# A change to a kernel

A Trainium2 kernel in raw Bass. Each change is traced through the code before it is run; then its result is given, and at the end why.

## The inputs

From the reference program:

~~~python
D_MODEL = 1024
BATCH = 1
SEQ = 2048
DEPTH = 1
CTX_LEN = 256
GRID_W = 64
D_MIX = D_MODEL
CHUNK = 128
EPS = 1e-6
RET_HEADS = 4
RET_WIDTH = D_MIX // 2
RET_DK = RET_WIDTH // RET_HEADS
RET_DV = RET_WIDTH // RET_HEADS
ROPE_BASE = 10000.0
SSD_WIDTH = D_MIX - RET_WIDTH
SSD_HEADDIM = 64
SSD_HEADS = SSD_WIDTH // SSD_HEADDIM
SSD_GROUPS = 2
SSD_HPG = SSD_HEADS // SSD_GROUPS
SSD_STATE = 128
SSD_CONV = 5
SSD_CONV_CH = SSD_WIDTH + 2 * SSD_GROUPS * SSD_STATE
D_PROJ = 4 * RET_WIDTH + SSD_WIDTH + SSD_CONV_CH + 2 * SSD_HEADS
MOE_GROUPS = 4
EXPERTS_PER_GROUP = 8
N_EXPERTS = MOE_GROUPS * EXPERTS_PER_GROUP
TOP_K = 2
D_EXPERT = D_MODEL // 2
MOE_BLOCK = 128
kernel_name = "hybrid_retention_ssd_hmoe_prefix_dit"
~~~

The reference program's inputs, by name, type and shape:

~~~text
x: float32 [1, 2048, 1024]
c: float32 [1, 1024]
ctx: float32 [1, 256, 1024]
c_ctx: float32 [1024]
w_mod: float32 [1, 1024, 6144]
b_mod: float32 [1, 6144]
norm_pre_mix: float32 [1, 1024]
norm_post_mix: float32 [1, 1024]
norm_pre_ffn: float32 [1, 1024]
norm_post_ffn: float32 [1, 1024]
w_in: float32 [1, 1024, 3600]
w_out: float32 [1, 1024, 1024]
ret_decay_f: float32 [1, 4]
ret_decay_b: float32 [1, 4]
ret_gn_w: float32 [1, 512]
ssd_conv_w: float32 [1, 5, 1024]
ssd_conv_b: float32 [1, 1024]
ssd_dt_bias_f: float32 [1, 8]
ssd_dt_bias_b: float32 [1, 8]
ssd_a_log_f: float32 [1, 8]
ssd_a_log_b: float32 [1, 8]
ssd_d: float32 [1, 8]
ssd_norm_w: float32 [1, 512]
moe_w_rg: float32 [1, 1024, 4]
moe_b_rg: float32 [1, 4]
moe_w_re: float32 [1, 4, 1024, 8]
moe_b_re: float32 [1, 4, 8]
moe_w_gate: float32 [1, 32, 1024, 512]
moe_w_up: float32 [1, 32, 1024, 512]
moe_w_down: float32 [1, 32, 512, 1024]
~~~

## The kernel

This version passes the check below. Parts that the changes do not touch are left out, as marked.

~~~python
import math
from contextlib import ExitStack
import numpy as np
import concourse.bass as bass
from concourse import mybir
F32 = mybir.dt.float32
I32 = mybir.dt.int32
F32R = mybir.dt.float32r
U32 = mybir.dt.uint32
ALU = mybir.AluOpType
ACT = mybir.ActivationFunctionType
AX = mybir.AxisListType.X
P = 128
D = 1024
KD = D // P
SEQ = 2048
# ... lines 17 to 19 left out
NL = SEQ // P
# ... lines 21 to 31 left out
NE = 32
DE = 512
STRIDE = SEQ
SKIP = 1 << 20
IDS = 3
# ... lines 37 to 41 left out
    def __init__(self, sem, per=1, credit=0):
        self.sem, self.per, self.credit = sem, per, credit
    def at(self, turn, n=None):
        return turn * self.per + (self.credit + (self.per if n is None else n))
class Landing:
    def __init__(self, sems, dmas=1, credit=0):
        self.sems, self.dmas, self.credit = sems, dmas, credit
    def sem(self, slot):
        return self.sems[slot]
    def at(self, use):
        return use * (16 * self.dmas) + (16 * self.dmas + self.credit)
class Kit:
# ... lines 54 to 60 left out
    def counter(self, name, per=1, credit=0):
        return Counter(self.semaphore(name), per, credit)
    def landing(self, name, slots=1, dmas=1, credit=0):
        return Landing([self.semaphore(f"{name}{s}") for s in range(slots)], dmas, credit)
# ... lines 65 to 68 left out
    def sb(self, name, shape, dt=F32, stack=None, side="left"):
        return (stack or self.keep).enter_context(self.nc.sbuf_tensor(name, shape, dt, side=side))
    def at(self, name, shape, offset, dt=F32):
        return self.nc.alloc_sbuf_tensor_at(name, shape, dt, offset=offset)
    def places(self, offset):
        taken = [-(-offset // 32) * 32]
# ... lines 75 to 113 left out
        "spare": kit.sb("spare_row", [P, 1], I32, side="right"),
# ... lines 115 to 117 left out
        "e_raw": kit.sb("e_w_whole", [P, 3, THIRD]),
# ... lines 119 to 123 left out
def tile_of(dram, t, lo=None, hi=None):
# ... lines 125 to 131 left out
def front(nc, kit, io, g, dram):
# ... lines 133 to 171 left out
    with ExitStack() as st:
        wh, wl = g["w_high"], g["w_low"]
# ... lines 174 to 235 left out
        row = kit.counter("mod_row")
# ... lines 237 to 245 left out
        x_in = kit.landing("x_in", 2)
# ... lines 247 to 261 left out
        whs = kit.counter("w_high_ready")
        wls = kit.counter("w_low_ready")
# ... lines 264 to 270 left out
        hTl = kit.counter("hT_low_ready", 2)
# ... lines 272 to 281 left out
        part = kit.counter("mod_part_sum")
# ... lines 283 to 305 left out
        def _(sp):
# ... lines 307 to 478 left out
        def _(pool):
# ... lines 480 to 494 left out
        def _(act):
# ... lines 496 to 518 left out
            def high(n):
                act.wait_ge(w_in.sem(n % 2), w_in.at(n // 2))
                nc.scalar.activation(piece(n)[1], piece(n)[0], ACT.Copy).then_inc(whs.sem, 1)
# ... lines 522 to 536 left out
            def high_first(n):
                c, ks = FIRST[n]
                act.wait_ge(first_in.sem(n % RING), first_in.at(n // RING))
                nc.scalar.activation(wh[:, PLACE[c], ks], w_first[:, n % RING], ACT.Copy).then_inc(fhs.sem, 1)
            def modulate_half(half):
# ... lines 542 to 552 left out
                nc.scalar.activation(hh[:, 0, ks, 0:P], hraw[:, ks], ACT.Copy).then_inc((hTh if half else hh0).sem, 1)
# ... lines 554 to 601 left out
            def take(t, b):
                o = b
                is_ready(act, 1, t, o)
                if t:
                    act.wait_ge(shifted.sem, shifted.at(t - 1, b + 1))
                else:
                    act.wait_ge(padded.sem, padded.at(0))
                    act.wait_ge(dtt.sem, dtt.at(0))
                    act.wait_ge(conv_in.sem(0), conv_in.at(0))
                nc.scalar.activation(chb[:, 2 * b:2 * b + 2, 4:4 + 2 * P], acc[:, o].rearrange("p (a b) -> p a b", a=2), ACT.Copy).then_inc(eact[1].sem, 1)
                act.wait_ge(eact[1].sem, LEFT[1][t, o])
                if t:
                    act.wait_ge(u_out.sem(b), u_out.at(t - 1))
                for c in (2 * b, 2 * b + 1):
                    nc.scalar.activation(v[:, c], chb[:, c, 0:OUT], ACT.Identity, bias=cb[:, c:c + 1], scale=cw[:, 0, c:c + 1]).then_inc(firsts.sem, 1)
# ... lines 617 to 655 left out
        def _(pe):
# ... lines 657 to 676 left out
            def products(p, s, o):
                c, j = OUTS[p][o]
                bank = acc[:, o % NB]
                if c in LAST:
                    pe.wait_ge(wls.sem, LAST[c])
# ... lines 682 to 708 left out
            def turn_mod(i):
                pe.wait_ge(row.sem, row.at(i))
# ... lines 711 to 742 left out
            for t in range(NGR):
                if t:
                    pe.wait_ge(hTl.sem, hTl.at(t))
                for o, (c, j) in enumerate(OUTS[0]):
                    if o in made(0, t):
                        if t == 0:
                            pe.wait_ge(hTl.sem, hTl.at(0, 2 if c == "dt" else j + 1))
# ... lines 750 to 767 left out
            def mod_sum(n):
                pe.wait_ge(part.sem, (n + 1) * KD)
# ... lines 770 to 789 left out
        def _(dve):
# ... lines 791 to 794 left out
            def low_h(t, j):
# ... lines 796 to 799 left out
                V.tensor_tensor(to, hraw[:], high_.bitcast(F32), ALU.subtract).then_inc(hTl.sem, 1)
            def low(n):
                whole, high_, low_ = piece(n)
                dve.wait_ge(whs.sem, n + 1)
                V.tensor_tensor(low_, whole, high_.bitcast(F32), ALU.subtract).then_inc(wls.sem, 1)
# ... lines 805 to 828 left out
            def low_first(n):
                c, ks = FIRST[n]
                dve.wait_ge(fhs.sem, n + 1)
                V.tensor_tensor(wl[:, PLACE[c], ks], w_first[:, n % RING], wh[:, PLACE[c], ks].bitcast(F32), ALU.subtract).then_inc(fls.sem, 1)
            def row_sums(n):
                i = BY_DVE[n]
                for k in range(KD):
                    if k % 4 == 0:
                        dve.wait_ge(wm_in.sem(2 * i + k // 4), wm_in.at(0))
                    for c in range(2):
                        part, scale, to = wm[i][:, k, 2 * P:4 * P], g["csil"][:, c, k:k + 1], msums[:, n, c]
                        if k == 0:
                            V.tensor_scalar(to, part, scale, None, ALU.mult).then_inc(by_rows.sem, 1)
                        else:
                            dve.wait_ge(by_rows.sem, by_rows.at(n, 2 * (k - 1) + c + 1))
                            V.scalar_tensor_tensor(out=to, in0=part, scalar=scale, in1=to, op0=ALU.mult, op1=ALU.add).then_inc(by_rows.sem, 1)
            def leave_row(i):
                dve.wait_ge(row_acc.sem, row_acc.at(i))
                V.tensor_copy(rows[:, i, 0:WIDE[i]], acc[:, i, 0:WIDE[i]]).then_inc(row.sem, 1)
            def columns(half):
# ... lines 849 to 851 left out
                for a in range(2):
                    V.tensor_tensor(g["cols"][:, a, ks], sums[:, a], bncol[:, a, ks, None].to_broadcast([P, 4, 2]), ALU.add).then_inc(cols.sem, 1)
                to = g["cols"][:, 1, ks]
                dve.wait_ge(cols.sem, cols.at(half, 2))
                V.scalar_tensor_tensor(out=to, in0=to, scalar=1.0, in1=bncol[:, 2, ks, None].to_broadcast([P, 4, 2]), op0=ALU.add, op1=ALU.mult).then_inc(cols.sem, 1)
            def low_half(half):
# ... lines 858 to 863 left out
                if half:
                    m.then_inc(hTl.sem, 1)
            dve.wait_ge(csilu.sem, csilu.at(0))
            for n in range(2):
                V.tensor_copy(both[:, :, n * 64:(n + 1) * 64], g["csil"][:, n, :, None].to_broadcast([P, KD, 64])).then_inc(spread.sem, 1)
# ... lines 869 to 918 left out
            def part_sum(m):
# ... lines 920 to 922 left out
                if k == 0:
                    if m:
                        dve.wait_ge(part.sem, m)
# ... lines 926 to 932 left out
                    V.tensor_scalar(to, raw[:, m % 2], scale, None, ALU.mult).then_inc(part.sem, 1)
                else:
                    dve.wait_ge(part.sem, m)
                    V.scalar_tensor_tensor(out=to, in0=raw[:, m % 2], scalar=scale, in1=to, op0=ALU.mult, op1=ALU.add).then_inc(part.sem, 1)
# ... lines 937 to 1022 left out
def states(nc, kit, io, g, dram):
    TURNS = NT + NCT
    with ExitStack() as st:
# ... lines 1026 to 1030 left out
        sb = kit.sb("s_sb", [P, 2, 2, 512], stack=st)
# ... lines 1032 to 1057 left out
        def _(sp):
            def load(t, ring, use, s, tile, back, state, stored):
# ... lines 1060 to 1064 left out
                sp.dma_start(uc[:, n], dram["u"][0:6, :, bass.ds(tile * P + u_start(tile), P)].rearrange("c p t -> p c t")).then_inc(u_in.sem(n), 16)
            turns(sp, load)
        @block.gpsimd
        def _(pool):
            pool.sem_inc(kds.sem, kds.credit)
# ... lines 1070 to 1082 left out
        def _(pe):
            pe.sem_inc(turned.sem, turned.credit)
            pe.sem_inc(ups.sem, ups.credit)
# ... lines 1086 to 1106 left out
        def _(act):
            act.sem_inc(bts.sem, bts.credit)
            def body(t, ring, use, s, tile, back, state, stored):
                act.wait_ge(turned.sem, turned.at(t, 2))
                act.wait_ge(ups.sem, ups.at(t - 2))
                nc.scalar.activation(bt[:, s], bT[:, s, 0:SG * P], ACT.Copy).then_inc(bts.sem, 1)
                if stored:
                    act.wait_ge(news.sem, news.at(t - 1))
                    act.dma_start(tile_of(dram["sb"], tile), state[:, s].rearrange("p a b -> p (a b)")).then_inc(s_out.sem(s), 16)
# ... lines 1116 to 1119 left out
        def _(dve):
            dve.sem_inc(xws.sem, xws.credit)
            dve.sem_inc(news.sem, news.credit)
# ... lines 1123 to 1139 left out
def mixing(nc, kit, io, g, dram):
    with ExitStack() as st:
# ... lines 1142 to 1145 left out
        sb = kit.sb("m_sb", [P, 2, 2, 512], stack=st)
# ... lines 1147 to 1173 left out
        y_out = kit.landing("m_y_out", 2, credit=16)
# ... lines 1175 to 1180 left out
        prod = kit.counter("m_products", 3, credit=3)
# ... lines 1182 to 1222 left out
        def _(sp):
            for s in range(2):
                sp.sem_inc(y_out.sem(s), y_out.credit)
# ... lines 1226 to 1237 left out
            def issue_u(s, tile):
                sp.dma_start(uc[:, s], dram["u"][:, :, bass.ds(tile * P + LATENT_AT, P)].rearrange("c p t -> p c t")).then_inc(u_in.sem(s), 16)
                sp.dma_start(sb[:, s].rearrange("p a b -> p (a b)"), tile_of(dram["sb"], tile)).then_inc(sb_in.sem(s), 16)
# ... lines 1241 to 1248 left out
            sp.dma_start(g["mod"][:].rearrange("p a b -> p (a b)"), dram["mod"].to_broadcast([P, 4 * D])).then_inc(mod_in.sem(0), 16)
# ... lines 1250 to 1252 left out
            def clear(n):
                rows = dram["ys"][n * P:(n + 1) * P, :].rearrange("p (h d) -> p h d", h=2)
                sp.dma_start(rows, zero[:].unsqueeze(1).to_broadcast([P, 2, D // 2])).then_inc(ys_init.sem(0), 16)
# ... lines 1256 to 1262 left out
            for s in range(2):
                sp.dma_start(g["r_x"][:, s], tile_of(io["x"].rearrange("o (t p) d -> (o t) p d", p=P), s)).then_inc(first_in.sem(0), 16)
                sp.wait_ge(y_out.sem(s), y_out.at(0))
# ... lines 1266 to 1268 left out
        def _(pool):
            nc.gpsimd.memset(zero[:], 0.0).then_inc(zeroed.sem, 1)
            for x in (davs, kds, dec, ssd_gated, ret_gated):
                pool.sem_inc(x.sem, x.credit)
            def spread(t, d):
                pool.wait_ge(prod.sem, prod.at(t - 1))
                nc.gpsimd.tensor_tensor(by(dav[:, d], SH), g["tri"][:, 2 * d].unsqueeze(1).to_broadcast([P, SH, P]),
                                        heads(tile_row(g["dd"], t + NCT, 2 + d), P), ALU.mult).then_inc(davs.sem, 1)
            def body(t, use, s):
# ... lines 1278 to 1287 left out
                if there(t):
                    pool.wait_ge(yrs.sem, yrs.at(t, 2))
                    pool.wait_ge(y_out.sem(s), y_out.at(use - 1))
# ... lines 1291 to 1303 left out
        def _(pe):
            for x in (turned, prod, yret, yssd, upr, ups):
                pe.sem_inc(x.sem, x.credit)
# ... lines 1307 to 1316 left out
            def body(t, use, s):
# ... lines 1318 to 1359 left out
                if there(t + 1):
# ... lines 1361 to 1366 left out
                    m.then_inc(prod.sem, 1)
# ... lines 1368 to 1370 left out
                    m.then_inc(prod.sem, 1)
# ... lines 1372 to 1376 left out
                    m.then_inc(prod.sem, 1)
            turns(pe, body)
        @block.scalar
        def _(act):
            for x in (left, exps, ssq, yrs, yssdn):
                act.sem_inc(x.sem, x.credit)
# ... lines 1383 to 1389 left out
            def body(t, use, s):
                if there(t + 1):
                    steps(t + 1)
                    act.wait_ge(turned.sem, turned.at(t + 1, 2))
                    act.wait_ge(prod.sem, prod.at(t, 1))
                    nc.scalar.activation(qk[:, 1], bank[:, 3], ACT.Copy).then_inc(left.sem, 1)
                    act.wait_ge(qdec.sem, qdec.at(t + 1))
                    nc.scalar.activation(qk[:, 0], bank[:, 2], ACT.Copy).then_inc(left.sem, 1)
# ... lines 1398 to 1404 left out
                if there(t + 1):
                    act.wait_ge(turned.sem, turned.at(t + 1, 3))
                    act.wait_ge(yssd.sem, yssd.at(t))
                    nc.scalar.activation(xs[:], bank[:, 2], ACT.Copy).then_inc(left.sem, 1)
                    act.wait_ge(turned.sem, turned.at(t + 1, 4))
                    act.wait_ge(ups.sem, ups.at(t))
                    nc.scalar.activation(bt[:], bank[:, 3, 0:SG * P], ACT.Copy).then_inc(left.sem, 1)
# ... lines 1412 to 1414 left out
                if there(t + 1):
                    act.wait_ge(prod.sem, prod.at(t + 1))
                    nc.scalar.activation(L[:].rearrange("p h n -> p (h n)"), bank[:, 5:7].rearrange("p a b -> p (a b)"), ACT.Exp).then_inc(exps.sem, 1)
                if there(t):
                    act.wait_ge(rstd.sem, rstd.at(t, 2))
                    act.wait_ge(y_out.sem(s), y_out.at(use - 1))
                    nc.scalar.activation(yc[:, s, 512:D], t1[:], ACT.Copy, scale=rs[:, 5:6]).then_inc(yssdn.sem, 1)
                    act.wait_ge(ret_gated.sem, ret_gated.at(t))
                    act.wait_ge(yssdn.sem, yssdn.at(t))
                    act.dma_start(tile_of(dram["y"], t + NCT), yc[:, s]).then_inc(y_out.sem(s), 16)
                    if s:
                        act.wait_ge(w_out_in.sem(0), w_out_in.at(0))
                        act.wait_ge(wn_whole.sem, wn_whole.at(0))
                        row = g["w_out"][:, bass.ds(use, 1), :].rearrange("p o f -> p (o f)")
                        nc.scalar.activation(row, row, ACT.Copy, scale=g["wn"][:, bass.ds(use, 1)]).then_inc(w_scaled.sem, 1)
            turns(act, body)
            for s in range(2):
                act.wait_ge(y_out.sem(s), y_out.at(NL // 2 - 1))
        @block.vector
        def _(dve):
            for x in (qdec, xws, sTs, gate, news, ysum):
                dve.sem_inc(x.sem, x.credit)
# ... lines 1437 to 1441 left out
            def body(t, use, s):
                if there(t):
                    tile = t + NCT
                    dve.wait_ge(spreads.sem, spreads.at(t))
                    dve.wait_ge(prod.sem, prod.at(t, 2))
                    nc.vector.tensor_tensor(G[:].rearrange("p (c r) n -> p c r n", c=SG), G[:].rearrange("p (c r) n -> p c r n", c=SG),
                                            bank[:, 7, 0:SG * P].rearrange("p (c n) -> p c n", c=SG).unsqueeze(2).to_broadcast([P, SG, SH // SG, P]), ALU.mult).then_inc(gate.sem, 1)
# ... lines 1449 to 1482 left out
                if there(t + 1):
# ... lines 1484 to 1487 left out
                    dve.wait_ge(prod.sem, prod.at(t + 1, 1))
                    nc.vector.tensor_tensor(sT[:], bank[:, 4], g["DT"][:].rearrange("p h n -> p (h n)"), ALU.mult).then_inc(sTs.sem, 1)
            turns(dve, body)
def residual(nc, kit, io, g, dram):
    with ExitStack() as st:
        w = g["w_out"]
        kit.fill("r_fill_first", 2048, st)
        wh = kit.sb("r_w_high", [P, KD, D], F32R, stack=st)
        wl = kit.sb("r_w_low", [P, KD, D], F32R, stack=st)
        wr = kit.sb("r_wr", [P, KD, NG + NE], stack=st)
        br = kit.sb("r_br", [P, NG + NE], stack=st)
        y, x = g["r_y"], g["r_x"]
        kit.fill("r_fill", 512, st)
        yT = kit.sb("r_yT", [P, 2, 2, KD, P], F32R, stack=st)
        hT = kit.sb("r_hT", [P, 2, KD, P], stack=st)
        sq = kit.sb("r_sq", [P, D], stack=st)
        ss = kit.sb("r_ss", [P, 4], stack=st)
# ... lines 1505 to 1510 stand in the diff
        pr = kit.ps("r_pr", [P, 512], st)
        iota = kit.sb("o_iota", [P, EPG], stack=st)
        first = kit.sb("o_first_slot", [P, NE], stack=st)
        row = kit.sb("o_row", [P, NL], I32, stack=st)
        token = kit.sb("o_token", [P, NL, 2, IDS], I32, stack=st)
        none = kit.sb("o_none", [P, NE * STRIDE // P // 4, IDS], I32, stack=st)
        spare = kit.sb("o_one_up", [P, P], stack=st)
# ... lines 1518 to 1529 left out
        oh = kit.sb("o_oh", [P, 2, 2, NE], stack=st)
        both = kit.sb("o_both", [P, 2, NE], stack=st)
        summed = kit.sb("o_summed", [P, NE], stack=st)
# ... lines 1533 to 1536 left out
        dn = kit.sb("o_dn", [P, 1], stack=st)
        rank = kit.sb("o_rank", [P, NE], stack=st)
        wr2 = kit.sb("o_wr2", [P, 2, NE], stack=st)
        sl = kit.sb("o_sl", [P, 2], stack=st)
        nb = kit.sb("o_nb", [1, NE], I32, stack=st)
# ... lines 1542 to 1550 stand in the diff
        ranked = kit.counter("o_ranked")
        counted = kit.counter("o_counted")
        NA, NB, RANK_READ = 15, 8, 5
        def chosen_at(r, k):
            return r * NA + max(r - 1, 0) * NB + k
        def placed_at(r, k):
            return min(r + 2, NL) * NA + r * NB + k
        w_l = kit.landing("r_w_in", dmas=NG + 3)
        y_in = kit.landing("r_y_in", 2)
        x_in = kit.landing("r_x_in", 2)
        x1_out = kit.landing("r_x1_out", 2, credit=16)
        h2_out = kit.landing("r_h2_out", 2, credit=16)
        whs = kit.counter("r_w_high_ready")
        wls = kit.counter("r_w_low_ready")
# ... lines 1565 to 1567 left out
        prod = kit.counter("r_product")
# ... lines 1569 to 1589 left out
        def _(sp):
            for s in range(2):
                sp.sem_inc(x1_out.sem(s), 16)
                sp.sem_inc(h2_out.sem(s), 16)
            def load_y(t, use, s):
                sp.dma_start(y[:, s], tile_of(dram["y"], t + NCT)).then_inc(y_in.sem(s), 16)
            def load_x(t, use, s):
                sp.dma_start(x[:, s], tile_of(io["x"].rearrange("o (t p) d -> (o t) p d", p=P), t)).then_inc(x_in.sem(s), 16)
            for s in range(2):
                sp.sem_inc(y_in.sem(s), 16)
                sp.sem_inc(x_in.sem(s), 16)
            sp.dma_start(spare[:], io["rel"][:, 2, :]).then_inc(spare_in.sem(0), 16)
            sp.dma_start(iota[:], io["iota8"]).then_inc(o_in.sem(0), 16)
            sp.dma_start(row[:], io["tokens"]).then_inc(o_in.sem(0), 16)
# ... lines 1604 to 1607 left out
            sp.dma_start(br[:, 0:NG], io["moe_b_rg"].to_broadcast([P, NG])).then_inc(one, 16)
            sp.dma_start(br[:, NG:NG + NE], io["moe_b_re"].rearrange("o g e -> o (g e)").to_broadcast([P, NE])).then_inc(one, 16)
            for t in range(2, NL):
# ... lines 1611 to 1614 left out
                if 3 <= t < 9:
                    if t == 3:
                        sp.wait_ge(wls.sem, wls.at(KD - 1))
                    third, n = divmod(t - 3, 2)
                    load_sixth(sp, io, g["e_raw"], 0, third, n, g["e_w_in"].sem(third))
        @block.gpsimd
        def _(pool):
            nc.gpsimd.memset(none[:, :, 0], SKIP).then_inc(zeroed.sem, 1)
            nc.gpsimd.memset(none[:, :, 2], 0).then_inc(zeroed.sem, 1)
            for s in range(2):
                nc.gpsimd.memset(l8[:, s], -3.0e38).then_inc(zeroed.sem, 1)
            nc.gpsimd.memset(summed[:], 0.0).then_inc(zeroed.sem, 1)
            pool.wait_ge(zeroed.sem, zeroed.at(0))
# ... lines 1628 to 1635 stand in the diff
            nc.gpsimd.tensor_scalar(g["spare"][:], row[:, 0:1], SEQ, None, ALU.add).then_inc(ruled.sem, 1)
            for k in range(2):
                nc.gpsimd.tensor_scalar(token[:, :, k, 0], row[:], 0, None, ALU.add).then_inc(ruled.sem, 1)
                nc.gpsimd.tensor_scalar(token[:, :, k, 1], row[:], 0, None, ALU.add).then_inc(ruled.sem, 1)
            def body(t, use, s):
# ... lines 1641 to 1643 left out
                if there(t - 4):
                    r = t - 4
                    if r == 0:
                        pool.wait_ge(ids_init.sem(0), ids_init.at(0))
                        pool.wait_ge(ruled.sem, ruled.at(0))
                    pool.wait_ge(step.sem, placed_at(r, NB))
                    for k in range(2):
                        pool.indirect_dma_start(dram["ids"], bass.IndirectOffsetOnAxis(ap=g["slots"][:, k, r:r + 1], axis=0), token[:, r, k], None).then_inc(ids_out.sem(0), 16)
                if there(t):
                    pool.wait_ge(ssq_y.sem, ssq_y.at(t))
# ... lines 1654 to 1659 stand in the diff
                pe.sem_inc(x_.sem, x_.credit)
            ident = g["ident"][:, :]
            def body(t, use, s):
                if there(t + 1):
                    pe.wait_ge(y_in.sem(1 - s), y_in.at(use + s))
# ... lines 1665 to 1671 left out
                if there(t):
# ... lines 1673 to 1676 left out
                    for k in range(KD):
                        pe.wait_ge(wls.sem, wls.at(k))
                        for part, with_ in ((0, wh), (0, wl), (1, wh)):
                            for n in range(2):
                                m = nc.tensor.matmul(py[:, s, n], yT[:, s, part, k], with_[:, k, n * 512:(n + 1) * 512], start=(k == 0 and part == 0 and with_ is wh),
                                                     stop=(k == KD - 1 and part == 1))
                    m.then_inc(prod.sem, 1)
                if there(t - 1):
# ... lines 1685 to 1689 left out
                    for k in range(KD):
                        m = nc.tensor.transpose(pT[:, k], h2[:, 1 - s, k * P:(k + 1) * P], ident)
                    m.then_inc(hTt.sem, 1)
                if there(t - 2):
# ... lines 1694 to 1696 left out
                    for k in range(KD):
                        m = nc.tensor.matmul(pl[:, 0:NG + NE], hT[:, s, k], wr[:, k], start=(k == 0), stop=(k == KD - 1))
                    m.then_inc(lgp.sem, 1)
                if there(t - 3):
# ... lines 1701 to 1706 left out
                    nc.tensor.matmul(pr[:, 0:NE], g["tri"][:, 3], both[:, r % 2], start=True, stop=False)
                    nc.tensor.matmul(pr[:, 0:NE], g["tri"][:, 4], summed[:], start=False, stop=True).then_inc(ranked.sem, 1)
                    if r == NL - 1:
                        nc.tensor.matmul(pr[:, NE:2 * NE], g["tri"][:, 4], both[:, r % 2], start=True, stop=False)
                        nc.tensor.matmul(pr[:, NE:2 * NE], g["tri"][:, 4], summed[:], start=False, stop=True).then_inc(counted.sem, 1)
            turns(pe, body)
        @block.scalar
        def _(act):
            def body(t, use, s):
                if there(t - 1):
# ... lines 1717 to 1722 stand in the diff
                        act.wait_ge(prod.sem, prod.at(t - 1))
                    nc.scalar.activation(yT[:, 1 - s, 0], pT[:], ACT.Copy).then_inc(yTh.sem, 1)
                if isinstance(t, int) and t == -1:
                    for k in range(KD):
                        nc.scalar.activation(wh[:, k], w[:, k], ACT.Copy).then_inc(whs.sem, 1)
                if there(t):
                    act.wait_ge(prod.sem, prod.at(t))
# ... lines 1730 to 1733 left out
                if there(t - 1):
                    act.wait_ge(hTt.sem, hTt.at(t - 1))
                    act.wait_ge(lgp.sem, lgp.at(t - 3)) if there(t - 3) else None
                    nc.scalar.activation(hT[:, 1 - s], pT[:], ACT.Copy).then_inc(hTs.sem, 1)
                    act.dma_start(tile_of(dram["h2"].rearrange("(t p) d -> t p d", p=P), t - 1), h2[:, 1 - s]).then_inc(h2_out.sem(1 - s), 16)
# ... lines 1739 to 1746 left out
            for s in range(2):
                act.wait_ge(x1_out.sem(s), x1_out.at(NL // 2 - 1))
                act.wait_ge(h2_out.sem(s), h2_out.at(NL // 2 - 1))
        @block.vector
        def _(dve):
            dve.sem_inc(lgs.sem, lgs.credit)
# ... lines 1753 to 1758 left out
            def choose_group(r):
# ... lines 1760 to 1768 left out
                V.tensor_tensor(le[:].rearrange("p a b -> p (a b)"), pl[:, NG:NG + NE], br[:, NG:NG + NE], ALU.add).then_inc(lgs.sem, 1)
# ... lines 1770 to 1791 left out
            def place(r):
# ... lines 1793 to 1808 left out
                if r == NL - 1:
                    link(V.tensor_scalar(nb[:], pr[0:1, NE:2 * NE], 1.0, float(P - 1), ALU.max, ALU.add))
                    link(V.tensor_single_scalar(g["blocks"][:], nb[:], 7, ALU.arith_shift_right))
            def body(t, use, s):
                if there(t + 1):
                    dve.wait_ge(yTh.sem, yTh.at(t + 1))
                    nc.vector.tensor_tensor(yT[:, 1 - s, 1], pT[:], yT[:, 1 - s, 0].bitcast(F32), ALU.subtract).then_inc(yTl.sem, 1)
                if isinstance(t, int) and t == -1:
                    for k in range(KD):
                        dve.wait_ge(whs.sem, whs.at(k))
                        nc.vector.tensor_tensor(wl[:, k], w[:, k], wh[:, k].bitcast(F32), ALU.subtract).then_inc(wls.sem, 1)
                if there(t - 1):
                    dve.wait_ge(rstd_x.sem, rstd_x.at(t - 1))
                    dve.wait_ge(h2_out.sem(1 - s), h2_out.at(use + (s - 2)))
                    dve.wait_ge(hTt.sem, hTt.at(t - 3)) if there(t - 3) else None
                    nc.vector.scalar_tensor_tensor(out=h2[:, 1 - s], in0=x1[:, 1 - s], scalar=ss[:, 3:4], in1=g["mod"][:, 2], op0=ALU.mult, op1=ALU.mult).then_inc(h2m.sem, 1)
                    dve.wait_ge(h2m.sem, h2m.at(t - 1))
                    nc.vector.tensor_tensor(h2[:, 1 - s], h2[:, 1 - s], g["mod"][:, 1], ALU.add).then_inc(h2s.sem, 1)
                if there(t):
# ... lines 1828 to 1832 left out
                    dve.wait_ge(x_in.sem(s), x_in.at(use))
# ... lines 1834 to 1840 left out
                    choose_experts(t - 3)
                    place(t - 4)
                if there(t - 2) and t != NL - 1:
                    choose(t - 2)
# ... lines 1845 to 1850 stand in the diff
    if third < 2:
        to = raw[:, third].rearrange("p (k n f) -> p k n f", k=KD, n=2)[:, :, n]
        eng.dma_start(to, io[src][0, bass.ds(e, 1), :, third * 256:(third + 1) * 256].rearrange("o (k p) f -> p (o k) f", p=P)).then_inc(landed, 16)
    else:
        to = raw[:, third, n * THIRD // 2:(n + 1) * THIRD // 2].rearrange("p (k f) -> p k f", k=2)
        eng.dma_start(to, io["moe_w_down"][0, bass.ds(e, 1), n * 256:(n + 1) * 256].rearrange("o (k p) f -> p (o k) f", p=P)).then_inc(landed, 16)
def load_third(eng, io, raw, e, third, landed):
    for n in range(2):
        load_sixth(eng, io, raw, e, third, n, landed)
def experts(nc, kit, io, g, dram):
    MAXB = NL
    HALF = THIRD // 2
    with ExitStack() as st:
        raw = g["e_raw"]
# ... lines 1865 to 1873 stand in the diff
        hid = kit.sb("e_hid", [P, DE], stack=st)
        hT = kit.sb("e_hT", [P, 2, DE // P, P], F32R, stack=st)
        y = kit.sb("e_y", [P, D], stack=st)
        pX = kit.ps("e_pX", [P, KD, P], st)
        pG = kit.ps("e_pG", [P, 2, 2, 256], st)
# ... lines 1879 to 1892 stand in the diff
        prodG = kit.counter("e_gate_up", 2, credit=2)
        sgs = kit.counter("e_silu", 2, credit=2)
        hids = kit.counter("e_hidden", 2, credit=6)
        hTt = kit.counter("e_hidden_transposed", 2, credit=2)
        hTs = kit.counter("e_hT_high_ready", 2, credit=2)
        hTl = kit.counter("e_hT_low_ready", 2, credit=2)
        prodY = kit.counter("e_down", 1, credit=1)
        ya = kit.counter("e_y_act", 1, credit=3)
        yd = kit.counter("e_y_dve", 1, credit=3)
        junk = kit.counter("e_paused")
        x1_early = kit.landing("c_x1_early_in", dmas=NL)
        block = st.enter_context(nc.Block())
        def over_blocks(eng, body, enter=None):
# ... lines 1906 to 1909 left out
            def one(following):
                body(eng.snap(count, min_val=0, max_val=2 * NE), eng.snap(at, min_val=0, max_val=NE * STRIDE - P), following)
                eng.reg_add(count, count, 1)
                eng.reg_add(at, at, P)
            def expert(e, following):
                blocks = eng.value_load(g["blocks"][0:1, bass.ds(e, 1)], min_val=1, max_val=MAXB)
                eng.reg_mov(at, e * STRIDE)
                if enter:
                    enter(e)
                if following is None:
# ... lines 1920 to 1932 left out
        def _(sp):
            def load(e):
                for third in range(3):
                    sp.wait_ge(wls.sem, wls.at(e - 1, 2 * third + 2))
                    load_third(sp, io, raw, e, third, w_in.sem(third))
            sp.wait_ge(x_in.sem(0), x_in.at(0))
# ... lines 1939 to 1942 left out
            with sp.Fori(NE // 4, NE) as e:
                load(e)
            for third in range(3):
                sp.wait_ge(wls.sem, wls.at(NE - 1, 2 * third + 2))
# ... lines 1947 to 1950 left out
        def _(pool):
            def shift(b):
                pool.wait_ge(hids.sem, hids.at(b - 3))
                pool.sem_inc(junk.sem, 1)
                pool.wait_ge(taken.sem, taken.at(b - 1))
                pool.sem_inc(junk.sem, 1)
                nc.gpsimd.tensor_copy(held[:, 0:2], held[:, 1:3]).then_inc(held_on.sem, 1)
            def take(b):
                pool.wait_ge(held_on.sem, held_on.at(b))
                pool.sem_inc(junk.sem, 1)
                nc.gpsimd.tensor_copy(held[:, 2], ids[:]).then_inc(taken.sem, 1)
            def gather(b):
                pool.wait_ge(xTt.sem, xTt.at(b - 1))
                pool.sem_inc(junk.sem, 1)
                pool.indirect_dma_start(xb[:], None, dram["h2"], bass.IndirectOffsetOnAxis(ap=ids[:, 0:1], axis=0), bounds_check=SEQ - 1, oob_is_err=False).then_inc(x_in.sem(0), 16)
            def scatter(b):
                pool.wait_ge(held_on.sem, held_on.at(b))
                pool.sem_inc(junk.sem, 1)
                pool.wait_ge(ya.sem, ya.at(b - 3))
                pool.wait_ge(yd.sem, yd.at(b - 3))
                pool.wait_ge(none.sem, none.at(0))
                pool.sem_inc(junk.sem, 1)
                pool.indirect_dma_start(dram["ys"], bass.IndirectOffsetOnAxis(ap=held[:, 0, 1:2], axis=0), y[:], None, compute_op=ALU.add).then_inc(y_out.sem(0), 16)
            def landed(b):
# ... lines 1975 to 1984 stand in the diff
                pool.sem_inc(junk.sem, 1)
                gather(b)
# ... lines 1987 to 2000 stand in the diff
                pool.sem_inc(junk.sem, 1)
                pool.wait_ge(hids.sem, hids.at(b + (n - 3)))
                pool.sem_inc(junk.sem, 1)
# ... lines 2004 to 2011 stand in the diff
                pe.sem_inc(x_.sem, x_.credit)
            ident = g["ident"][:, :]
            def turn_x(b):
                pe.wait_ge(x_in.sem(0), x_in.at(b))
                pe.wait_ge(xTl.sem, xTl.at(b - 1))
                for k in range(KD):
                    m = nc.tensor.transpose(pX[:, k], xb[:, k * P:(k + 1) * P], ident)
                m.then_inc(xTt.sem, 1)
            def turn_h(b, half):
                pe.wait_ge(hids.sem, hids.at(b, half + 1))
                pe.wait_ge(hTl.sem, hTl.at(b - 1, half + 1))
# ... lines 2023 to 2025 left out
            def body(b, row, following, e=None):
                for half in range(2):
                    pe.wait_ge(hids.sem, hids.at(b - 1, half + 1))
                    pe.wait_ge(xTs.sem, xTs.at(b))
                    pe.wait_ge(wls.sem, wls.at(expert_of[0], 2 * half + 2))
                    for k in range(KD):
                        w = slice(k * 512, (k + 1) * 512)
                        nc.tensor.matmul(pG[:, half], xT[:, 0, k], wh[:, half, w], start=(k == 0), stop=False)
                        nc.tensor.matmul(pG[:, half], xT[:, 0, k], wl[:, half, w], start=False, stop=False)
                    pe.wait_ge(xTl.sem, xTl.at(b))
                    for k in range(KD):
                        m = nc.tensor.matmul(pG[:, half], xT[:, 1, k], wh[:, half, k * 512:(k + 1) * 512], start=False, stop=(k == KD - 1))
                    m.then_inc(prodG.sem, 1)
                def down(k, part, with_, first=False, last=False):
                    for n in range(2):
                        c0 = k * D + n * 512
                        m = nc.tensor.matmul(pY[:, n], hT[:, part, k], with_[:, 2, c0:c0 + 512], start=first, stop=last)
# ... lines 2043 to 2046 left out
                pe.wait_ge(yd.sem, yd.at(b - 1))
                pe.wait_ge(wls.sem, wls.at(expert_of[0], 6))
                pe.wait_ge(hTs.sem, hTs.at(b, 1))
                for k in (0, 1):
                    down(k, 0, wh, first=(k == 0))
                    down(k, 0, wl)
                turn_h(b, 1)
                pe.wait_ge(hTl.sem, hTl.at(b, 1))
                for k in (0, 1):
                    down(k, 1, wh)
                pe.wait_ge(hTs.sem, hTs.at(b, 2))
                for k in (2, 3):
                    down(k, 0, wh)
                    down(k, 0, wl)
                pe.wait_ge(hTl.sem, hTl.at(b, 2))
                for k in (2, 3):
                    m = down(k, 1, wh, last=(k == 3))
                m.then_inc(prodY.sem, 1)
# ... lines 2065 to 2071 stand in the diff
        @block.scalar
        def _(act):
            for x_ in (xTs, sgs, hTs, ya):
                act.sem_inc(x_.sem, x_.credit)
            def xT_copy(b):
                act.wait_ge(xTt.sem, xTt.at(b))
                act.wait_ge(prodG.sem, prodG.at(b - 1))
                nc.scalar.activation(xT[:, 0], pX[:], ACT.Copy).then_inc(xTs.sem, 1)
            def high(e, third):
                act.wait_ge(w_in.sem(third), w_in.at(e))
                for n in range(2):
                    part = slice(n * HALF, (n + 1) * HALF)
                    nc.scalar.activation(wh[:, third, part], raw[:, third, part], ACT.Copy).then_inc(whs.sem, 1)
            def body(b, row, following):
                for half in range(2):
                    act.wait_ge(prodG.sem, prodG.at(b, half + 1))
                    nc.scalar.activation(sg[:, half], pG[:, half, 0], ACT.Silu).then_inc(sgs.sem, 1)
                    if following is not None and half == 0:
                        high(following, 0)
                for half in range(2):
                    act.wait_ge(hTt.sem, hTt.at(b, half + 1))
                    act.wait_ge(prodY.sem, prodY.at(b - 1))
                    nc.scalar.activation(hT[:, 0, 2 * half:2 * half + 2], pH[:, half, 0:2], ACT.Copy).then_inc(hTs.sem, 1)
                    if half == 0:
                        xT_copy(b + 1)
                if following is not None:
                    high(following, 1)
                act.wait_ge(prodY.sem, prodY.at(b))
                act.wait_ge(y_out.sem(0), y_out.at(b + 2))
# ... lines 2101 to 2119 stand in the diff
            def low(e, third):
                for n in range(2):
                    part = slice(n * HALF, (n + 1) * HALF)
                    dve.wait_ge(whs.sem, whs.at(e, 2 * third + n + 1))
                    nc.vector.tensor_tensor(wl[:, third, part], raw[:, third, part], wh[:, third, part].bitcast(F32), ALU.subtract).then_inc(wls.sem, 1)
            def body(b, row, following):
                for half in range(2):
                    dve.wait_ge(sgs.sem, sgs.at(b, half + 1))
                    dve.wait_ge(hTt.sem, hTt.at(b - 1, half + 1))
                    if half == 0:
                        dve.wait_ge(held_on.sem, held_on.at(b + 2))
                    nc.vector.scalar_tensor_tensor(out=hid[:, half * 256:(half + 1) * 256], in0=sg[:, half], scalar=held[:, 1, 2:3].bitcast(F32), in1=pG[:, half, 1], op0=ALU.mult, op1=ALU.mult).then_inc(hids.sem, 1)
                    if following is not None and half == 0:
                        low(following, 0)
                for half in range(2):
                    dve.wait_ge(hTs.sem, hTs.at(b, half + 1))
                    nc.vector.tensor_tensor(hT[:, 1, 2 * half:2 * half + 2], pH[:, half, 0:2], hT[:, 0, 2 * half:2 * half + 2].bitcast(F32), ALU.subtract).then_inc(hTl.sem, 1)
                    if half == 0:
                        xT_low(b + 1)
                if following is not None:
                    low(following, 1)
                dve.wait_ge(prodY.sem, prodY.at(b))
                dve.wait_ge(y_out.sem(0), y_out.at(b + 2))
# ... lines 2143 to 2150 stand in the diff
            over_blocks(dve, body)
EARLY = 12
def early_x1(g, t):
    if t >= EARLY:
        return g["x1_rest"][:, t - EARLY]
    return g["e_raw"][:, t // 4, t % 4 * D:(t % 4 + 1) * D]
def combine(nc, kit, io, g, dram):
    GROUP = 2
    with ExitStack() as st:
# ... lines 2160 to 2163 left out
        o_out = kit.landing("c_out", dmas=NL)
# ... lines 2165 to 2171 left out
        def _(sp):
# ... lines 2173 to 2179 left out
        def _(act):
# ... lines 2181 to 2186 left out
        def _(pool):
            for n in range(NL // GROUP):
                pool.wait_ge(ssq.sem, ssq.at(n * GROUP + GROUP - 1))
                span = slice(n * GROUP, (n + 1) * GROUP)
                rstd_root(nc, g, pool, eps_added, n, 1, ss[:, 1, span], ss[:, 0, span], D).then_inc(rstd.sem, 1)
        @block.vector
        def _(dve):
# ... lines 2194 to 2204 left out
def program(nc, io):
    kit = Kit(nc)
    g = globals_of(kit)
    def scratch(name, shape):
        return nc.dram_tensor(name, shape, F32).ap()
    dram = {
        "tok": scratch("by_token", (NT, P, NTOK)),
        "dt": scratch("steps_by_channel", (32, NT * P)),
        "hh": scratch("modulated_high", (NT // 2, P, KD * 2 * P)),
        "hl": scratch("modulated_low", (NT // 2, P, KD * 2 * P)),
        "u": scratch("convolved", (NCH, P, NT * P + LATENT_AT)),
        "mod": scratch("modulation_rest", (1, 4 * D)),
        "sb": scratch("backward_states", (NT, P, D)),
# ... lines 2218 to 2224 stand in the diff
    for part in ("w_high", "w_low"):
        g[part + "_at"] = nc.sbuf_base + 3 * KD * 512 * 4
        g[part] = kit.sb(part, [P, 4, KD, 512], F32R, stack=first_only)
    for stage in (front, states, mixing, residual, experts, combine):
        if stage is front:
            g.update(routing_globals_of(kit))
            g.update(mixing_globals_of(kit, tables))
        if stage is states:
            first_only.close()
            g.update(after_front_of(kit, rows, mixing_only))
            g["w_out"] = g["e_raw"][:, 0:2].rearrange("p a b -> p (a b)").rearrange("p (k n) -> p k n", k=KD)
        if stage is residual:
            mixing_only.close()
# ... lines 2238 to 2243 stand in the diff
            g["x1_rest"] = kit.sb("x1_rest", [P, NL - EARLY, D])
    kit.keep.close()
_INS = ['x', 'c', 'ctx', 'c_ctx', 'w_mod', 'b_mod', 'norm_pre_mix', 'norm_post_mix', 'norm_pre_ffn',
        'norm_post_ffn', 'w_in', 'w_out', 'ret_decay_f', 'ret_decay_b', 'ret_gn_w', 'ssd_conv_w',
        'ssd_conv_b', 'ssd_dt_bias_f', 'ssd_dt_bias_b', 'ssd_a_log_f', 'ssd_a_log_b', 'ssd_d',
        'ssd_norm_w', 'moe_w_rg', 'moe_b_rg', 'moe_w_re', 'moe_b_re', 'moe_w_gate', 'moe_w_up', 'moe_w_down']
_OUTS = [((1, SEQ, D), 'float32')]
def constants():
# ... lines 2252 to 2254 left out
    t = np.arange(SEQ)
    ang = np.stack([(t // 64)[:, None] * freq, (t % 64)[:, None] * freq], 1)
    cos = np.repeat(np.cos(ang)[:, :, None], 2, 2).reshape(SEQ, P)
    sin = np.stack([-np.sin(ang), np.sin(ang)], 2).reshape(SEQ, P)
# ... lines 2259 to 2291 left out
~~~

## The check

Each version is built for the chip and then run in the instruction-level simulator with its race detector on. The run must end, and the outputs must be finite and agree with the reference within bounds. A version can fail by a data race, a semaphore race, a deadlock, NaN or inf, wrong values, a read of memory that it has not written, or a refusal by the build. The simulator fills memory that was never written with NaN and refuses most reads of bytes that still belong to an earlier tile. The race detector takes semaphore waits and drains, with what follows from them, as order. Queue order serves between TensorE's matmuls and transposes, except in the row-tile case below; on another engine it does not order a compute instruction's write after an earlier compute instruction's read, whatever the distance. It also counts as data races, when nothing orders them, two engines on one PSUM bank and 32-partition quadrant, reads included; two matmuls from different row tiles of one tiling mode into one bank and quadrant; and two Pool instructions in which different Q7 cores both read or both write the same 16 partitions, the cores being counted from each operand's start partition. A wait on an engine's compute instruction covers its earlier compute instructions. Most reads of SBUF or PSUM bytes last written under another tensor's name are refused, padding included.

## Change 1, to the kernel above

~~~diff
--- before.py
+++ after.py
@@ -1505,6 +1505,10 @@
         yn = kit.sb("r_yn", [P, D], stack=st)
         x1 = kit.sb("r_x1", [P, 2, D], stack=st)
         h2 = kit.sb("r_h2", [P, 2, D], stack=st)
+        g["e_high_at"], g["e_low_at"] = wh, wl
+        eh = wh[:].rearrange("p k n -> p (k n)")[:, 0:THIRD]
+        el = wl[:].rearrange("p k n -> p (k n)")[:, THIRD:2 * THIRD]
+        ewhs, ewls = g["e_whs"], g["e_wls"]
         pT = kit.ps("r_pT", [P, KD, P], st)
         py = kit.ps("r_py", [P, 2, 2, 512], st)
         pl = kit.ps("r_pl", [P, 512], st)
@@ -1542,9 +1546,10 @@
         o_in = kit.landing("o_const_in", dmas=2)
         spare_in = kit.landing("o_spare_in")
         ruled = kit.counter("o_const_ready", 9)
-        ids_init = kit.landing("o_ids_init", dmas=4)
+        ids_init = kit.landing("o_ids_init", dmas=5)
         ids_out = kit.landing("o_ids_out", dmas=2)
         zeroed = kit.counter("o_zeroed", 5)
+        cleared = kit.counter("o_first_rows_cleared")
         spared = kit.counter("o_spare_rows_set")
         step = kit.counter("o_step")
         asked = kit.counter("o_exp_done", 2)
@@ -1628,8 +1633,10 @@
             pool.wait_ge(spare_in.sem(0), spare_in.at(0))
             nc.gpsimd.tensor_scalar(none[:, :, 1], spare[:], float(SEQ - 1), None, ALU.add).then_inc(spared.sem, 1)
             pool.wait_ge(spared.sem, spared.at(0))
-            for part in dram["ids"].rearrange("(q p n) o -> q p (n o)", q=4, p=P):
+            for part in dram["ids"][0:NE * STRIDE].rearrange("(q p n) o -> q p (n o)", q=4, p=P):
                 pool.dma_start(part, none[:].rearrange("p n o -> p (n o)")).then_inc(ids_init.sem(0), 16)
+            pool.dma_start(dram["ids"][NE * STRIDE:NE * STRIDE + P], none[:, 0]).then_inc(ids_init.sem(0), 16)
+            nc.gpsimd.memset(g["e_x"][:], 0.0).then_inc(cleared.sem, 1)
             pool.wait_ge(o_in.sem(0), o_in.at(0))
             for n in range(NG):
                 nc.gpsimd.tensor_scalar(first[:, n * EPG:(n + 1) * EPG], iota[:], float(STRIDE), float(n * EPG * STRIDE), ALU.mult, ALU.add).then_inc(ruled.sem, 1)
@@ -1654,6 +1661,12 @@
                     rstd_root(nc, g, pool, eps_y, t, 1, ss[:, 2:3], ss[:, 0:1], D).then_inc(rstd_y.sem, 1)
             turns(pool, body)
             pool.wait_ge(ids_out.sem(0), ids_out.at(NL - 1))
+            pool.dma_start(g["e_ids"][:], dram["ids"][0:P, :]).then_inc(g["e_ids_in"].sem(0), 16)
+            pool.wait_ge(cleared.sem, cleared.at(0))
+            for s in range(2):
+                pool.wait_ge(h2_out.sem(s), h2_out.at(NL // 2 - 1))
+            pool.wait_ge(g["e_ids_in"].sem(0), g["e_ids_in"].at(0))
+            pool.indirect_dma_start(g["e_x"][:], None, dram["h2"], bass.IndirectOffsetOnAxis(ap=g["e_ids"][:, 0:1], axis=0), bounds_check=SEQ - 1, oob_is_err=False).then_inc(g["e_x_in"].sem(0), 16)
         @block.tensor
         def _(pe):
             for x_ in (hTt, lgp):
@@ -1717,6 +1730,12 @@
                     act.wait_ge(x1s.sem, x1s.at(t - 1))
                     nc.scalar.activation(sq[:], x1[:, 1 - s], ACT.Square, accum_out=ss[:, 1:2]).then_inc(ssq_x.sem, 1)
                     act.dma_start(tile_of(dram["x1"], t - 1), x1[:, 1 - s]).then_inc(x1_out.sem(1 - s), 16)
+                if t == NL:
+                    act.wait_ge(g["e_w_in"].sem(0), g["e_w_in"].at(0))
+                    act.wait_ge(prod.sem, prod.at(NL - 1))
+                    for n in range(2):
+                        part = slice(n * THIRD // 2, (n + 1) * THIRD // 2)
+                        nc.scalar.activation(eh[:, part], g["e_raw"][:, 0, part], ACT.Copy).then_inc(ewhs.sem, 1)
                 if there(t + 1):
                     act.wait_ge(yTt.sem, yTt.at(t + 1))
                     if there(t - 1):
@@ -1845,6 +1864,11 @@
                 if there(t - 3) and t != NL - 1:
                     place(t - 3)
             turns(dve, body)
+            dve.sem_inc(ewls.sem, ewls.credit)
+            for n in range(2):
+                part = slice(n * THIRD // 2, (n + 1) * THIRD // 2)
+                dve.wait_ge(ewhs.sem, ewhs.at(0, n + 1))
+                nc.vector.tensor_tensor(el[:, part], g["e_raw"][:, 0, part], eh[:, part].bitcast(F32), ALU.subtract).then_inc(ewls.sem, 1)
 THIRD = KD * DE
 def load_sixth(eng, io, raw, e, third, n, landed):
     src = ("moe_w_gate", "moe_w_up")[n]
@@ -1865,9 +1889,8 @@
         kit.fill("e_fill_first", 2048, st)
         wh = kit.sb("e_w_high", [P, 3, THIRD], F32R, stack=st)
         wl = kit.sb("e_w_low", [P, 3, THIRD], F32R, stack=st)
-        ids = kit.sb("e_ids", [P, IDS], I32, stack=st)
+        ids, xb = g["e_ids"], g["e_x"]
         held = kit.sb("e_rows_held", [P, 3, IDS], I32, stack=st)
-        xb = kit.sb("e_x", [P, D], stack=st)
         kit.fill("e_fill", 512, st)
         xT = kit.sb("e_xT", [P, 2, KD, P], F32R, stack=st)
         sg = kit.sb("e_sg", [P, 2, 256], stack=st)
@@ -1879,14 +1902,12 @@
         pH = kit.ps("e_pH", [P, 2, 4, P], st)
         pY = kit.ps("e_pY", [P, 2, 512], st)
         w_in = g["e_w_in"]
-        ids_in = kit.landing("e_ids_in")
-        x_in = kit.landing("e_x_in")
+        ids_in, x_in = g["e_ids_in"], g["e_x_in"]
         y_out = kit.landing("e_y_out")
         held_on = kit.counter("e_rows_held_on")
-        taken = kit.counter("e_rows_taken", 1, credit=1)
-        none = kit.counter("e_rows_none", 4)
-        whs = kit.counter("e_w_high_ready", 6)
-        wls = kit.counter("e_w_low_ready", 6, credit=6)
+        taken = kit.counter("e_rows_taken")
+        none = kit.counter("e_rows_none", 2)
+        whs, wls = g["e_whs"], g["e_wls"]
         xTt = kit.counter("e_x_transposed", 1, credit=1)
         xTs = kit.counter("e_xT_high_ready", 1, credit=1)
         xTl = kit.counter("e_xT_low_ready", 1, credit=1)
@@ -1975,10 +1996,12 @@
                 pool.wait_ge(y_out.sem(0), y_out.at(b))
                 pool.sem_inc(junk.sem, 1)
             def load(b, row, following):
+                b = b + 1
                 shift(b)
                 take(b)
                 pool.wait_ge(taken.sem, taken.at(b))
                 pool.sem_inc(junk.sem, 1)
+                row = row + P if following is None else following * STRIDE
                 pool.dma_start(ids[:], dram["ids"][bass.ds(row, P), :]).then_inc(ids_in.sem(0), 16)
                 scatter(b)
                 pool.wait_ge(ids_in.sem(0), ids_in.at(b))
@@ -1987,14 +2010,12 @@
                 landed(b)
                 pool.wait_ge(x_in.sem(0), x_in.at(b))
                 pool.sem_inc(junk.sem, 1)
-            pool.wait_ge(none.sem, none.at(0, 2))
+            pool.sem_inc(held_on.sem, 1)
+            pool.sem_inc(taken.sem, 1)
+            pool.sem_inc(y_out.sem(0), 16)
+            pool.wait_ge(none.sem, none.at(0, 1))
             count = over_blocks(pool, load)
             b = pool.snap(count, min_val=0, max_val=2 * NE)
-            shift(b)
-            take(b)
-            scatter(b)
-            gather(b)
-            landed(b)
             for n in (1, 2):
                 pool.wait_ge(held_on.sem, held_on.at(b + (n - 1)))
                 pool.wait_ge(taken.sem, taken.at(b))
@@ -2004,8 +2025,6 @@
                 nc.gpsimd.tensor_copy(held[:, 0:3 - n], held[:, 1:4 - n]).then_inc(held_on.sem, 1)
                 scatter(b + n)
                 landed(b + n)
-            pool.wait_ge(x_in.sem(0), x_in.at(b))
-            pool.sem_inc(junk.sem, 1)
         @block.tensor
         def _(pe):
             for x_ in (xTt, prodG, hTt, prodY):
@@ -2065,7 +2084,7 @@
             expert_of = [None]
             def enter(e):
                 expert_of[0] = e
-            for _ in range(6):
+            for _ in range(2):
                 nc.tensor.matmul(pG[:, 0], ident, g["mod"][:, 0, 0:512], start=True, stop=True)
             turn_x(0)
             over_blocks(pe, body, enter)
@@ -2101,19 +2120,16 @@
                 nc.scalar.activation(y[:, 0:512], pY[:, 0], ACT.Copy).then_inc(ya.sem, 1)
                 if following is not None:
                     high(following, 2)
-            high(0, 0)
             high(0, 1)
             xT_copy(0)
             high(0, 2)
             over_blocks(act, body)
         @block.vector
         def _(dve):
-            for x_ in (xTl, hids, hTl, yd, wls, taken):
+            for x_ in (xTl, hids, hTl, yd):
                 dve.sem_inc(x_.sem, x_.credit)
-            nc.vector.tensor_copy(ids[:], g["spare"][:, 0:1].to_broadcast([P, IDS])).then_inc(none.sem, 1)
             nc.vector.tensor_copy(held[:], g["spare"][:, 0:1].unsqueeze(2).to_broadcast([P, 3, IDS])).then_inc(none.sem, 1)
             nc.vector.memset(y[:], 0.0).then_inc(none.sem, 1)
-            nc.vector.memset(xb[:], 0.0).then_inc(none.sem, 1)
             def xT_low(b):
                 dve.wait_ge(xTs.sem, xTs.at(b))
                 nc.vector.tensor_tensor(xT[:, 1], pX[:], xT[:, 0].bitcast(F32), ALU.subtract).then_inc(xTl.sem, 1)
@@ -2143,8 +2159,6 @@
                 nc.vector.tensor_copy(y[:, 512:D], pY[:, 1]).then_inc(yd.sem, 1)
                 if following is not None:
                     low(following, 2)
-            dve.wait_ge(taken.sem, taken.at(0))
-            low(0, 0)
             low(0, 1)
             xT_low(0)
             low(0, 2)
@@ -2218,7 +2232,7 @@
         "y": scratch("mixed", (NT, P, D)),
         "x1": scratch("after_mixing", (NL, P, D)),
         "h2": scratch("second_norm", (SEQ, D)),
-        "ids": nc.dram_tensor("tokens_sorted", (NE * STRIDE, IDS), I32).ap(),
+        "ids": nc.dram_tensor("tokens_sorted", (NE * STRIDE + P, IDS), I32).ap(),
         "ys": scratch("rows_summed", (SEQ + P, D)),
     }
     first_only, rows, tables, mixing_only = (ExitStack() for _ in range(4))
@@ -2238,6 +2252,12 @@
             tables.close()
             kit.retire()
             g["e_w_in"] = kit.landing("e_w_in", 3, dmas=2)
+            g["e_ids_in"] = kit.landing("e_ids_in")
+            g["e_x_in"] = kit.landing("e_x_in")
+            g["e_whs"] = kit.counter("e_w_high_ready", 6)
+            g["e_wls"] = kit.counter("e_w_low_ready", 6, credit=6)
+            g["e_ids"] = kit.sb("e_ids", [P, IDS], I32, side="right")
+            g["e_x"] = kit.sb("e_x", [P, D], side="right")
         stage(nc, kit, io, g, dram)
         if stage is residual:
             rows.close()
~~~

### Trace

1. The diff in order.
 - Residual, views: `eh` is elements 0:4096 of `r_w_high`, `el` is elements 4096:8192 of `r_w_low`. Keys `e_high_at` and `e_low_at` are stored, and `e_whs`/`e_wls` are fetched.
 - Residual, counts: `ids_init` goes from 4 to 5 DMAs, and counter `cleared` is new.
 - Residual, Pool: the id rearrange is cut to `NE * STRIDE` rows, one DMA fills the P tail rows, and `e_x` gets a memset. After `turns` come an ids load, waits, and the gather of block 0.
 - Residual, ScalarE at `t == NL`: two copies of `e_raw[:, 0]` into `eh`. VectorE afterwards: `ewls` credit and two subtractions into `el`.
 - Experts, names: `ids`, `xb`, their landings and `whs`/`wls` come from `g`. `taken` loses its credit, and `none` becomes 2 per turn.
 - Experts, Pool: `load` works on b+1 and on the next row. Three `sem_inc` are added, and the tail drops block N's steps and the final `x_in` wait.
 - Experts, others: PE warm-ups go from 6 to 2. `high(0, 0)`, `low(0, 0)`, the copy into `ids` and the memset of `xb` go.
 - Program: `ids` DRAM grows by P rows, and new landings, counters, `e_ids` and `e_x` are made before residual.

2. The tail rows. Is `none[:, 0]` filled and of the right shape? It is [P, 3]. Columns 0 and 2 are memset before `zeroed.at(0)`, and column 1 is covered by `spared.at(0)`; both waits precede the DMA. The four main parts still cover 65536 rows and the fifth covers 128. The scatter at r == 0 waits for `ids_init.at(0)` = 80, which is five DMAs of 16. This closes.

3. The early gather inputs. `ids_out.at(NL - 1)` is 15*32+32 = 512, all 32 scatters, before the ids load. The gather then waits `cleared` = 1, both `h2_out` at 7*16+32 = 144 (credit 16 plus eight stores), and `e_ids_in` = 16. Ids, rows and the cleared destination are all settled first. `e_x` and `e_ids` keep one name across the stages, so the later reads of `xb` are under the writer's name.

4. ScalarE copy at `t == NL`. Could it overwrite weights PE still reads? `prod.at(15)` = 16 comes after the last product matmul, which is the last reader of both weight tensors. The source wait is `e_w_in.sem(0)` = 32, both halves of third 0. VectorE then waits `ewhs` at 1 and 2. Earlier VectorE reads of `wh` precede `wls`, which PE waited for. No race appears here.

5. Counts carried over.
 - `ewls` ends at 6+2 = 8. PE waits `wls.at(0, 2)` = 8 for third 0, and the SP reload of raw third 0 waits for the same value.
 - `whs` ends at 2, and `high(0, 1)` takes it to 4. `low(0, 1)` waits `whs.at(0, 3)` = 3 and `at(0, 4)` = 4.
 - All of these agree.

6. Pool pipeline in experts. The start values are `held_on` 1, `taken` 1, `y_out` 16, `ids_in` 16 and `x_in` 16.
 - First load, b = 1: `hids.at(-2)` = 4 against credit 6, and `taken.at(0)` = 1. The shift gives `held_on` 2, the take gives `taken` 2, ids wait for 32, the gather waits `xTt.at(0)`, and y lands at 32.
 - Second load, b = 2: `hids.at(-1)` = 6, `held_on` 3, y lands at 48. VectorE body 0 needs `held_on.at(2)` = 3, and by then `held[:, 1]` holds block 0's ids. ScalarE body 0 needs `y_out.at(2)` = 48.
 - Last: loads 1 to N are followed by N+1 and N+2, the same scatters as before. The row past the last block is at most 65536, with P rows there.
 - There is no deadlock in these counts.

7. Is the first ids load ordered after gather 0 reads `e_ids`? Residual issues the gather and its Pool code ends without waiting `e_x_in`. In experts the path to `pool.dma_start(ids[:], ...)` holds waits on `none`, `hids`, `taken` and `held_on`. None of them follows from `x_in`; only the later `gather(1)` waits for PE's transpose. The Trainium skill's DMA page says the completion semaphore is what orders dependent DMAs. Whether the offsets count as read at issue or until landing is not printed, nor is the Block exit. This stays a possible race.

8. Where do the precomputed weights land against where experts reads them? `r_w_high` follows a 2048 fill and is 32 KiB; `r_w_low` starts 32 KiB above it. `el` starts 16 KiB further, 48 KiB from the base. `e_w_high` follows a 2048 fill and is 3*16 = 48 KiB, so `e_w_low` starts at 48 KiB. If the bases agree, the addresses match: `eh` is third 0 of `e_w_high` and `el` is third 0 of `e_w_low`.

9. Under which name are those bytes written? Experts still has `wh = kit.sb("e_w_high", [P, 3, THIRD], F32R, stack=st)` and the matching `e_w_low`, new tensors under new names. The stored `e_high_at` and `e_low_at` are used in no printed line, and no changed line reads them. Third 0 of expert 0 was written only through `r_w_high` and `r_w_low`. With `high(0, 0)` and `low(0, 0)` gone, the remaining calls write thirds 1 and 2, and `high(following, 0)` fills third 0 only for the following expert.

10. The first reader. PE body 0 waits `xTs.at(0)` and `wls.at(0, 2)` = 8, already met, then issues `nc.tensor.matmul(pG[:, half], xT[:, 0, k], wh[:, half, w], ...)` with half = 0. That reads `e_w_high` third 0, bytes last written under `r_w_high`. The check refuses such a read even though the numbers in place would be right. `wl[:, 0]` meets the same refusal.

11. Space: `e_x` moves from the experts stage to the right side during residual, 4 KiB plus a few bytes for ids. The residual total cannot be formed from the printed lines, so no refusal is derived.

12. Weighing. The ids load against gather 0 is possible and depends on how offset reads are counted. The read of `wh[:, 0]` under a name that never wrote it happens on every schedule at expert 0's first product. The forecast is a refused read of another tensor's bytes.

Verdict before the run: it reads memory that it has not written, or goes out of bounds (chance of passing: 6 in 100).

### Result

The version read memory that it had not written, or went out of bounds.

~~~text
RuntimeError: Attempt to read data for sbuf tensor e_w_high (id: 156) accessed memory that's potentially conflicting with
  - r_w_high (line 70, 
~~~

## Trying a fix

Steps 9 and 10 found this fault: `e_w_high` (id 156) in the message is the reader, the first product's `wh[:, half, w]`, and `r_w_high` the writer, through `eh`. "line 70" belongs to `r_w_high`; the rest is cut. `el` and `wl[:, 0]` have the same slip.

~~~diff
--- before.py
+++ after.py
@@ -1493,5 +1493,7 @@
         w = g["w_out"]
         kit.fill("r_fill_first", 2048, st)
+        g["e_high_at"] = nc.sbuf_base
         wh = kit.sb("r_w_high", [P, KD, D], F32R, stack=st)
+        g["e_low_at"] = nc.sbuf_base + THIRD * 4
         wl = kit.sb("r_w_low", [P, KD, D], F32R, stack=st)
         wr = kit.sb("r_wr", [P, KD, NG + NE], stack=st)
@@ -1506,7 +1508,6 @@
         x1 = kit.sb("r_x1", [P, 2, D], stack=st)
         h2 = kit.sb("r_h2", [P, 2, D], stack=st)
-        g["e_high_at"], g["e_low_at"] = wh, wl
-        eh = wh[:].rearrange("p k n -> p (k n)")[:, 0:THIRD]
-        el = wl[:].rearrange("p k n -> p (k n)")[:, THIRD:2 * THIRD]
+        eh = g["e_high_first"] = kit.at("e_high_first", [P, THIRD], g["e_high_at"], F32R)
+        el = g["e_low_first"] = kit.at("e_low_first", [P, THIRD], g["e_low_at"], F32R)
         ewhs, ewls = g["e_whs"], g["e_wls"]
         pT = kit.ps("r_pT", [P, KD, P], st)
@@ -1890,4 +1891,6 @@
         wh = kit.sb("e_w_high", [P, 3, THIRD], F32R, stack=st)
         wl = kit.sb("e_w_low", [P, 3, THIRD], F32R, stack=st)
+        wh_of = (g["e_high_first"], wh[:, 1], wh[:, 2])
+        wl_of = (g["e_low_first"], wl[:, 1], wl[:, 2])
         ids, xb = g["e_ids"], g["e_x"]
         held = kit.sb("e_rows_held", [P, 3, IDS], I32, stack=st)
@@ -2050,9 +2053,9 @@
                     for k in range(KD):
                         w = slice(k * 512, (k + 1) * 512)
-                        nc.tensor.matmul(pG[:, half], xT[:, 0, k], wh[:, half, w], start=(k == 0), stop=False)
-                        nc.tensor.matmul(pG[:, half], xT[:, 0, k], wl[:, half, w], start=False, stop=False)
+                        nc.tensor.matmul(pG[:, half], xT[:, 0, k], wh_of[half][:, w], start=(k == 0), stop=False)
+                        nc.tensor.matmul(pG[:, half], xT[:, 0, k], wl_of[half][:, w], start=False, stop=False)
                     pe.wait_ge(xTl.sem, xTl.at(b))
                     for k in range(KD):
-                        m = nc.tensor.matmul(pG[:, half], xT[:, 1, k], wh[:, half, k * 512:(k + 1) * 512], start=False, stop=(k == KD - 1))
+                        m = nc.tensor.matmul(pG[:, half], xT[:, 1, k], wh_of[half][:, k * 512:(k + 1) * 512], start=False, stop=(k == KD - 1))
                     m.then_inc(prodG.sem, 1)
                 def down(k, part, with_, first=False, last=False):
@@ -2101,5 +2104,5 @@
                 for n in range(2):
                     part = slice(n * HALF, (n + 1) * HALF)
-                    nc.scalar.activation(wh[:, third, part], raw[:, third, part], ACT.Copy).then_inc(whs.sem, 1)
+                    nc.scalar.activation(wh_of[third][:, part], raw[:, third, part], ACT.Copy).then_inc(whs.sem, 1)
             def body(b, row, following):
                 for half in range(2):
@@ -2138,5 +2141,5 @@
                     part = slice(n * HALF, (n + 1) * HALF)
                     dve.wait_ge(whs.sem, whs.at(e, 2 * third + n + 1))
-                    nc.vector.tensor_tensor(wl[:, third, part], raw[:, third, part], wh[:, third, part].bitcast(F32), ALU.subtract).then_inc(wls.sem, 1)
+                    nc.vector.tensor_tensor(wl_of[third][:, part], raw[:, third, part], wh_of[third][:, part].bitcast(F32), ALU.subtract).then_inc(wls.sem, 1)
             def body(b, row, following):
                 for half in range(2):
~~~

Third 0 of both halves now has one name in both stages, `e_high_first` and `e_low_first`, for every write and read. No count changes and no space is added. The patch rests on `nc.sbuf_base` being the start of the next left tensor, on `kit.at` accepting an overlap, and on the two stages' bases agreeing. The possible race of step 7, the first ids load against gather 0, may have been hidden by this fault. Chance of passing: 62 in 100.

The patched version stopped with an error in the simulator.

~~~text
RuntimeError: Attempt to update semaphore #148 e_y_out0 in software dma but it must start at 0 and instead its value is 16
~~~

### A second try, on top of the first

The first fault is gone: the refusal of `e_w_high` no longer shows, and another fault that it hid does. Semaphore #148, `e_y_out0`, held 16 when a software DMA updated it. The 16 is `pool.sem_inc(y_out.sem(0), 16)`, a line of the change that stands in for the dropped first scatter. The first Pool `indirect_dma_start` in `scatter(1)` then updates that semaphore, which the Trainium skill's DMA page wants at 0 at first DMA use. The repair has to drop the 16 and lower every threshold by 16: a landing credit of -16 makes `at(b)` equal 16*b. That reaches ScalarE, VectorE and Pool alike. The other two `sem_inc` go to semaphores that compute instructions raise. Where the line stood, a wait on `x_in.at(0)` closes step 7's doubt.

~~~diff
--- before.py
+++ after.py
@@ -1907,5 +1907,5 @@
         w_in = g["e_w_in"]
         ids_in, x_in = g["e_ids_in"], g["e_x_in"]
-        y_out = kit.landing("e_y_out")
+        y_out = kit.landing("e_y_out", credit=-16)
         held_on = kit.counter("e_rows_held_on")
         taken = kit.counter("e_rows_taken")
@@ -2016,5 +2016,5 @@
             pool.sem_inc(held_on.sem, 1)
             pool.sem_inc(taken.sem, 1)
-            pool.sem_inc(y_out.sem(0), 16)
+            pool.wait_ge(x_in.sem(0), x_in.at(0))
             pool.wait_ge(none.sem, none.at(0, 1))
             count = over_blocks(pool, load)
~~~

The first scatter now finds `e_y_out0` at 0 and takes it to 16, which is `y_out.at(1)`; body 0 waits `at(2)` = 32, two scatters, and the tail ends at 16*(N+2). The order is unchanged. The added wait holds after gather 0, which residual has issued, so it cannot deadlock. What remains is the first patch's assumption that both stages' bases agree, and any fault later than the first scatter, which no run has reached. Chance of passing: 77 in 100.

The patched version passed the check.

The run confirms that the refused read and the start value are both gone; it was not run on a chip. The -16 credit cures the semaphore fault. The first patch only changes the names of the same bytes, and nothing printed ties the experts' base to residual's; an assert there would.

## Why change 1 failed

The check's own rule decides the first fault: most reads of bytes last written under another tensor's name are refused, this matmul's among them. Before the change, `high(0, 0)` and `low(0, 0)` wrote those bytes under the experts' names. By step 8's arithmetic a chip would read the right values, so on this point only the checker objects; not run on a chip.

The second fault has a different rule. A semaphore that a software DMA updates must be at 0 at its first DMA use, as the Trainium skill's DMA page also asks. Before the change no start value was needed, because the scatter of the first turn raised the count itself. A credit on `x1_out` or `h2_out` is no precedent: their stores are issued from ScalarE, not from Pool.

The trace in hindsight. Steps 8 to 10 decided the first refusal. One phrase of step 6, "the same scatters as before", holds for the last two scatters but is false of the whole run: scatters 1 to N+2 match, but scatter 0 is gone, so the total falls from N+3 to N+2. Step 6 lists `y_out` 16 among the start values and checks the waits, yet does not ask whether a software DMA may begin on a semaphore that is not 0; that was the second fault.

Step 8's "If the bases agree" is borne out by the passing run, though no printed line asserts it. Step 7's doubt rested on an unprinted Block exit and on how offset reads are counted. The patched version puts a wait in that place, so its run does not settle the doubt. Step 11 formed no total, and the build ran through.

To carry over. When work for a later stage is moved into an earlier one, check that its result is written under the same tensor handle that the later stage reads; matching addresses alone do not satisfy this checker. When a dropped DMA is replaced by a start value, check that its semaphore may start above 0; a software DMA's may not, so lower the waits instead.
